# Two gated feed-forwards around gated-delta and state-space token mixing, with norms

A Trainium2 kernel in Tile, and a series of changes to it. Each change is traced through the code, then its result is given.

The kernel runs a feed-forward, a mixer of eight gated-delta heads and sixteen state-space heads, a second feed-forward and a final norm over 1024 tokens. The feed-forwards, and the input projections of the later delta heads, use seven-product block multiplication on operands split into high and low F32R parts, accumulated in PSUM. While the first feed-forward runs, the generator `win_units` is stepped by `next(side, None)` in `gate_up_all` and by `Down.prep`; it stores seven prepared weight units per chunk into `wu_scr`. The first `NESTED` heads take plain weight tiles through `w_seq` and `next_w`, and the others read `wu_scr` back through `unit_load` into four slots. Tile orders reads and writes by the tracked tiles and hands out each tag's slots.

## The inputs

The reference program's inputs, by name, type and shape:

~~~text
x: float32 [1, 1024, 1024]
ffn1_norm: float32 [1, 1024]
ffn1_w_gate: float32 [1, 1024, 2816]
ffn1_w_up: float32 [1, 1024, 2816]
ffn1_w_down: float32 [1, 2816, 1024]
mix_norm: float32 [1, 1024]
w_in: float32 [1, 1024, 6688]
gdn_conv_w: float32 [1, 4, 3072]
gdn_a_log: float32 [1, 8]
gdn_dt_bias: float32 [1, 8]
gdn_norm_w: float32 [1, 128]
ssm_conv_w: float32 [1, 4, 1536]
ssm_conv_b: float32 [1, 1536]
ssm_a_log: float32 [1, 16]
ssm_dt_bias: float32 [1, 16]
ssm_d: float32 [1, 16]
ssm_norm_w: float32 [1, 1024]
w_out: float32 [1, 2048, 1024]
ffn2_norm: float32 [1, 1024]
ffn2_w_gate: float32 [1, 1024, 2816]
ffn2_w_up: float32 [1, 1024, 2816]
ffn2_w_down: float32 [1, 2816, 1024]
final_norm: float32 [1024]
~~~

## The kernel

This version passes the check below. Parts that the changes do not touch are left out, as marked.

~~~python
from contextlib import ExitStack, nullcontext
import numpy as np
import concourse.bacc as bacc
import concourse.bass as bass
import concourse.tile as tile
from concourse import bass_utils, mybir
from concourse._compat import with_exitstack
from concourse.masks import make_identity
F32 = mybir.dt.float32
F32R = mybir.dt.float32r
I32 = mybir.dt.int32
BF16 = mybir.dt.bfloat16
AF = mybir.ActivationFunctionType
ALU = mybir.AluOpType
AX = mybir.AxisListType
PSUM = bass.MemoryType.PSUM
DRAM = bass.MemoryType.DRAM
P = 128
L = 1024
D = 1024
NB = L // P
NK = D // P
D_FF = 2816
NF2 = D_FF // 256
EPS = 1e-6
GH = 8
SH = 16
NG = GH + SH
DOWN_STEPS = [(i, min(2, NF2 - i)) for i in range(0, NF2, 2)]
COL_Q, COL_K, COL_V, COL_GZ = 0, 1024, 2048, 3072
COL_BA = 4096
COL_SZ = 4112
COL_XS = 5136
COL_B = 6160
COL_C = 6416
COL_DT = 6672
NEG = -1.0e30
# ... lines 38 to 44 left out
):
    nc = tc.nc
    V, A, G, T = nc.vector, nc.scalar, nc.gpsimd, nc.tensor
    ps = ctx.enter_context(tc.tile_pool(name="ps", bufs=1, space=PSUM))
    dram = ctx.enter_context(tc.tile_pool(name="dram", bufs=1, space=DRAM))
    const = ctx.enter_context(tc.tile_pool(name="const", bufs=1))
    wp = ctx.enter_context(tc.tile_pool(name="wp", bufs=2))
    ha = ctx.enter_context(tc.tile_pool(name="ha", bufs=1, reuse_waits="tile"))
    PS_BUFS = {"pj": 3, "mx": 2, "sc": 2, "oo": 1}
    def psum(tag):
        return ps.tile([P, 512], F32, name="ps_" + tag, tag=tag, bufs=PS_BUFS[tag])
    x_v = x[0].rearrange("(b p) d -> p b d", p=P)
    out_v = out[0].rearrange("(b p) d -> p b d", p=P)
    x_scr = dram.tile([P, NB, D], F32, name="x_scr")
    z_scr = [dram.tile([P, L], F32, name=f"z_scr{i}") for i in range(GH)]
    hid_scr = [{(m, i): dram.tile([P, c, 512], F32, name=f"hid_scr{n}_{m}_{i}")
                for m in range(1, 8) for i, c in DOWN_STEPS} for n in range(2)]
    g_scr = dram.tile([NG, L], F32, name="g_scr")
    wu_scr = [dram.tile([P, 7, 2, 512], F32, name=f"wu_scr{i}") for i in range(2 * (GH - 3))]
    t_scr = {m: dram.tile([P, 2, 4, 512], F32, name=f"t_scr{m}") for m in (4, 5, 6, 7)}
    mix_scr = [dram.tile([P, NB, 256], F32, name=f"mix_scr{i}") for i in range(4)]
    ssm_scr = [dram.tile([P, 2, L], F32, name=f"ssm_scr{i}") for i in range(4)]
    ident = const.tile([P, P], F32, name="ident")
    make_identity(nc, ident)
    triu = const.tile([P, P], F32, name="triu")
# ... lines 70 to 72 left out
    ones = const.tile([P, P], F32, name="ones")
    G.memset(ones, 1.0)
    cols = const.tile([P, 96 + 48 + 12 + 9 + 24], F32, name="cols")
# ... lines 76 to 80 left out
    def load_cols(pool):
        st = pool.tile([96, P], F32, name="colst", tag="q")
        st2 = pool.tile([93, P], F32, name="colst2", tag="q")
# ... lines 84 to 94 left out
    def rsqrt_into(pool, y, v, tag):
# ... lines 96 to 98 left out
        t = pool.tile([P, n], F32, name="rs_t", tag=tag)
# ... lines 100 to 103 left out
    def mm3(o, wh, wl, mh, ml, first, last):
        T.matmul(o, lhsT=wh, rhs=mh, start=first, stop=False)
        T.matmul(o, lhsT=wh, rhs=ml, start=False, stop=False)
        return T.matmul(o, lhsT=wl, rhs=mh, start=False, stop=last)
    def wsplit(pool, st, tag):
        sh = list(st.shape)
        hi = pool.tile(sh, F32R, name="whi" + tag, tag="whi" + tag)
        lo = pool.tile(sh, F32R, name="wlo" + tag, tag="wlo" + tag)
        for j in range(2):
            if sh[1] < NK:
                n = sh[1] // 2
                sl = (slice(None), slice(j * n, (j + 1) * n))
            else:
                sl = (slice(None), slice(None), slice(j * P, (j + 1) * P))
            A.copy(out=hi[sl], in_=st[sl])
            V.tensor_tensor(out=lo[sl], in0=st[sl], in1=hi[sl].bitcast(F32), op=ALU.subtract)
        return hi, lo
    def load_cols_w(w, c0, c1=None):
        st = wp.tile([P, NK, 256], F32, name="wst", tag="wst")
# ... lines 123 to 129 left out
    def load_rows_w(pool, w, r0, tag):
        st = wp.tile([P, 2, D], F32, name="wst", tag="wst")
        nc.sync.dma_start(out=st, in_=w[r0:r0 + 256].rearrange("(c p) d -> p c d", p=P))
        return wsplit(pool, st, tag)
    def blocks(pool, name):
        t = [pool.tile([P, D], F32, name=name, tag=f"x{b}") for b in range(NB)]
        return t
    def rms_stats(pool, xt, b0, nb, junk):
        ss = pool.tile([P, nb], F32, name="ss")
        for i in range(nb):
            A.activation(out=junk, in_=xt[b0 + i], func=AF.Square, accum_out=ss[:, i:i + 1])
        v = pool.tile([P, nb], F32, name="ssv")
        V.tensor_scalar(out=v, in0=ss, scalar1=1.0 / D, scalar2=EPS, op0=ALU.mult, op1=ALU.add)
        r = pool.tile([P, nb], F32, name="rstd")
        rsqrt_into(pool, r, v, "rst")
        return r
    def normalise(half, pool, xt, tags=None, jtag=None):
        junk = (pool.tile([P, D], BF16, name="junk", tag="q") if jtag is None else
                ha.tile([P, D], BF16, name="junk", tag=jtag))
        r = rms_stats(pool, xt, half * 4, 4, junk)
        xns = []
        for i in range(4):
# ... lines 152 to 154 left out
            else:
                if i % 2 == 0:
                    xn2 = hbp[0].tile([P, 2, D], F32, name="xn", tag=tags[i // 2])
# ... lines 158 to 164 left out
    def normalise_pairs(pool, xt, jtag):
        junk = ha.tile([P, 2, D], BF16, name="junk2", tag=jtag)
        sums = [pool.tile([P, 2], F32, name="ss") for _ in range(2)]
# ... lines 168 to 172 left out
        for i in range(2):
            v = pool.tile([P, 2], F32, name="ssv")
            V.tensor_scalar(out=v, in0=sums[i], scalar1=1.0 / D, scalar2=EPS, op0=ALU.mult, op1=ALU.add)
            r = pool.tile([P, 2], F32, name="rstd")
# ... lines 177 to 182 left out
    def transposed(xns, k):
        pt = psum("sc")
        for i in range(4):
            T.transpose(pt[:, i * P:(i + 1) * P], xns[i][:, k * P:(k + 1) * P], ident)
        return pt
    hbp = []
    def new_ht():
        return ([ha.tile([P, 2, L], F32R, name="hhi", tag=f"h{i}") for i in range(4)],
                [ha.tile([P, 2, L], F32R, name="hlo", tag=f"h{i + 4}") for i in range(4)])
    def hsl(h, k, s):
        return h[k // 2][:, k % 2, s]
    def norm_ht(half, xns, wcol, hhi, hlo):
        ts = slice(half * 512, (half + 1) * 512)
        for k in range(NK):
            pt = transposed(xns, k)
            m = A.mul(out=hsl(hhi, k, ts), in_=pt, mul=wcol[:, k:k + 1])
            V.scalar_tensor_tensor(out=hsl(hlo, k, ts), in0=pt, scalar=wcol[:, k:k + 1],
                                   in1=hsl(hhi, k, ts).bitcast(F32), op0=ALU.mult, op1=ALU.subtract)
        return m
    def split2(hi, lo, src):
        return (A.copy(out=hi, in_=src),
                V.tensor_tensor(out=lo, in0=src, in1=hi.bitcast(F32), op=ALU.subtract))
    def split(hi, lo, src):
        return split2(hi, lo, src)[1]
    B_TAGS = {2: (ha, "h0", "h1"), 4: (ha, "h2", "h3"), 7: (ha, "h4", "h5"), 6: (ha, "h6", "h7"),
              3: (None, "b0", "b1"), 1: (None, "b2", "b3"), 5: (None, "b4", "b5")}
    def b_op(H, m):
        if m not in H:
            pool, th, tl = B_TAGS[m]
            pool = pool or hbp[0]
            H[m] = (pool.tile([P, 4, 512], F32R, name=f"bh{m}", tag=th),
                    pool.tile([P, 4, 512], F32R, name=f"bl{m}", tag=tl))
        return H[m]
    def b_first(pool, x0, wcol, H, r11):
        for k in range(4):
            A.mul(out=r11[:, k], in_=transposed(x0, k), mul=wcol[:, k:k + 1])
            split(b_op(H, 2)[0][:, k], b_op(H, 2)[1][:, k], r11[:, k])
            t = pool.tile([P, 512], F32, name="bs4", tag="q")
# ... lines 221 to 223 left out
    def b_second(pool, x0, x1, wcol, H, r11, r22, between):
        def operand(m, k, f):
            t = pool.tile([P, 512], F32, name="bs", tag="q")
            f(t)
            return split2(b_op(H, m)[0][:, k], b_op(H, m)[1][:, k], t)
        def scaled(pt, kx, other, op):
            return lambda t: V.scalar_tensor_tensor(out=t, in0=pt, scalar=wcol[:, kx:kx + 1], in1=other,
                                                    op0=ALU.mult, op1=op)
# ... lines 232 to 245 left out
    A_GROUPS = ((3, 2, 1, 5), (4, 7, 6))
    def a_load(w, p):
        raw = wp.tile([P, NK, 256], F32, name="wst", tag="wst")
        nc.sync.dma_start(out=raw, in_=w.rearrange("(k p) c -> p k c", p=P)[:, :, p * 256:(p + 1) * 256])
        return raw
    def a_ops(pool, *prods):
        hi = wp.tile([P, 4, 4, P], F32R, name="ah", tag="whi")
        lo = wp.tile([P, 4, 4, P], F32R, name="al", tag="wlo")
        for i, (raw, m, ops) in enumerate(prods):
# ... lines 255 to 258 left out
            if isinstance(v, tuple):
                t = pool.tile([P, 4, P], F32, name="as", tag="q")
# ... lines 261 to 265 left out
    A_START = (((0, 2), (0, 4), (1, 2), (1, 4)), ((0, 3), (1, 3), (0, 6), (1, 6)),
               ((0, 5), (1, 5), (0, 7), (1, 7)), ((0, 1), (1, 1)))
    def a_start(pool, raws, ops, n):
        a_ops(pool, *((raws[j], m, ops[j]) for j, m in A_START[n]))
    def prod(H, bank, ops, m, first):
        (wh, wl), (bh, bl) = ops[m], H[m]
        for k in range(4):
            a, z = first and k == 0, k == 3
            T.matmul(bank, lhsT=wh[:, k], rhs=bh[:, k], start=a, stop=False, skip_group_check=True)
            T.matmul(bank, lhsT=wh[:, k], rhs=bl[:, k], start=False, stop=False, skip_group_check=True)
            T.matmul(bank, lhsT=wl[:, k], rhs=bh[:, k], start=False, stop=z, skip_group_check=True)
    def open_bank(H, st, c, m, t, tag=None):
        bank = st[c] = psum(tag or {"c12": "pj", "c21": "mx", "c11": "pj", "c22": "oo"}[c])
        prod(H, bank, st, m, True)
        if t is not None:
            A.copy(out=t, in_=bank)
            st[f"m{m}"] = t
    def first_products(pool, H, ops):
        for st in ops:
            open_bank(H, st, "c21", 2, pool.tile([P, 512], F32, name="m2f"))
            prod(H, st["c21"], st, 4, False)
        for st in ops:
            open_bank(H, st, "c12", 3, pool.tile([P, 512], F32, name="m3", tag="q"))
    def gate_up_all(pool, H, w_gate, w_up, scr, raws, ops, last, work, tail, side):
        todo = [(p, w) for p in range(NF2) for w in (w_gate, w_up)]
        loads = todo[4:]
        def wtile(gate, name):
            return work.tile([P, 512], F32, name=name, tag="sg" if gate else "mu", bufs=8 if gate else 3)
        def next_load():
            raws.pop(0)
            if loads:
                pn, wn = loads.pop(0)
                raws.append(a_load(wn, pn))
# ... lines 299 to 306 left out
        def gated(o, bank, j):
            if j == 0:
                return A.activation(out=o, in_=bank, func=AF.Silu)
            return V.tensor_tensor(out=o, in0=bank, in1=o, op=ALU.mult)
        with tc.issue_after(last[0].ins), tc.issue_after(last[1].ins):
            for j, st in enumerate(ops):
# ... lines 313 to 316 left out
                if j == 0:
                    gated(s12, st["c12"], 0)
                    silu = gated(s21, st["c21"], 0)
                    grp = a_ops(pool, *((raws[0], m, nxt[0]) for m in A_GROUPS[0]))
        with tc.issue_after(silu.ins), tc.issue_after(grp[0].ins), tc.issue_after(grp[1].ins):
            grp = a_ops(pool, *((raws[0], m, nxt[0]) for m in A_GROUPS[1]))
        next_load()
        with tc.issue_after(grp[1].ins):
            gated(s12, ops[1]["c12"], 1)
            gated(s21, ops[1]["c21"], 1)
# ... lines 327 to 331 left out
        def first_hid(after):
            with tc.issue_after(after[1].ins):
                for j, st in enumerate(ops):
# ... lines 335 to 337 left out
                    if j == 0:
                        A.activation(out=pp, in_=pp, func=AF.Silu)
                        A.activation(out=r, in_=r, func=AF.Silu)
                        s11, s22 = pp, r
                V.tensor_tensor(out=s11, in0=pp, in1=s11, op=ALU.mult)
# ... lines 343 to 345 left out
        for i, (p, w) in enumerate(todo):
# ... lines 347 to 352 left out
            def prep(grp):
                if nxt:
                    made = a_ops(pool, *((raws[0], m, nxt[0]) for m in A_GROUPS[grp]))
                    if i == 2 and grp == 0:
                        first_hid(made)
                    with ExitStack() as pins:
                        if i == 4:
                            for e in made:
                                pins.enter_context(tc.issue_after(e.ins))
                        for _ in range(0 if i < 4 else 1 + grp):
                            next(side, None)
                elif tail:
                    tail.pop(0)()
                if raws and grp == 1:
                    next_load()
            def wt(name):
                return wtile(gate, name)
            open_bank(H, st, "c12", 3, pool.tile([P, 512], F32, name="m3", tag="q"))
# ... lines 371 to 380 left out
            if gate:
                s12, s21 = wt("sg12"), wt("sg21")
                A.activation(out=s12, in_=st["c12"], func=AF.Silu)
                A.activation(out=s21, in_=st["c21"], func=AF.Silu)
            else:
                s11, s12, s21, s22 = sg
                V.tensor_tensor(out=s12, in0=st["c12"], in1=s12, op=ALU.mult)
# ... lines 388 to 393 left out
            if gate:
                A.activation(out=pp, in_=pp, func=AF.Silu)
                A.activation(out=r, in_=r, func=AF.Silu)
                sg = pp, s12, s21, r
            else:
                V.tensor_tensor(out=s11, in0=pp, in1=s11, op=ALU.mult)
                V.tensor_tensor(out=s22, in0=r, in1=s22, op=ALU.mult)
                hid_store(work, scr, p, s12, s22, s11, s21)
    HID_OPS = {1: (0, 3, ALU.add), 2: (2, 3, ALU.add), 3: (0,), 4: (3,), 5: (0, 1, ALU.add),
               6: (2, 0, ALU.subtract), 7: (1, 3, ALU.subtract)}
    W_OPS = {1: (0, 3, ALU.add), 2: (0,), 3: (1, 3, ALU.subtract), 4: (2, 0, ALU.subtract), 5: (3,),
             6: (0, 1, ALU.add), 7: (2, 3, ALU.add)}
    DOWN_ORDER = (3, 2, 5, 4, 1, 6, 7)
    BANKS_A, BANKS_B = ("pj", "pj", "pj", "oo"), ("sc", "sc", "mx", "mx")
    def hid_store(work, scr, p, *blk):
        for m in DOWN_ORDER:
            x, *y = HID_OPS[m]
            t = blk[x]
            if y:
                t = work.tile([P, 512], F32, name="hs", tag="hs", bufs=5)
# ... lines 414 to 416 left out
    class Down:
        def __init__(self, w_down, scr, tail):
# ... lines 419 to 421 left out
            self.todo = [(m, i, n) for m in DOWN_ORDER for i, n in DOWN_STEPS]
            self.ready, self.cnt = [], 0
            self.keep = {}
            self.side = iter(())
        def block(self, m, blk, i, n, raw):
# ... lines 427 to 429 left out
            else:
                if m == first and i % 4 == 0:
                    self.keep[blk, i // 4] = ha.tile([P, 2, 2, 512], F32, name=f"keep{blk}", tag=tags[i // 4])
# ... lines 433 to 437 left out
        def prep(self):
            if self.cnt % 5 not in (0, 3):
                next(self.side, None)
            if not self.todo:
                return
            m, i, n = self.todo.pop(0)
            c, self.cnt = self.cnt, self.cnt + 1
            raw = wp.tile([P, 2, 2, 512], F32, name="wst", tag="wst")
            x, *y = W_OPS[m]
            src = self.block(m, x, i, n, raw[:, 0])
            other = self.block(m, y[0], i, n, raw[:, 1]) if y else None
            hraw = hbp[0].tile([P, 2, 512], F32, name="hraw", tag=f"b{3 + c % 3}")
            nc.sync.dma_start(out=hraw[:, 0:n], in_=self.scr[m, i])
            if y:
                V.tensor_tensor(out=raw[:, 0, 0:n], in0=src, in1=other, op=y[1])
                src = raw[:, 0, 0:n]
            w = wp.tile([P, 2, 2, 512], F32R, name="wd", tag=("whi", "wlo")[c % 2])
            th = "b3" if self.tail > 3 and not self.todo else f"b{c % 3}"
            h = hbp[0].tile([P, 2, 2, 512], F32R, name="hid", tag=th)
            split(h[:, 0, 0:n], h[:, 1, 0:n], hraw[:, 0:n])
            self.last = split2(w[:, 0, 0:n], w[:, 1, 0:n], src)
            self.ready.append((h, w, n))
    def down_all(dtmp, xt, x_src, dn, before_last, first_done, early, done):
        def temps(name, pool, tags):
            ts = [pool.tile([P, 2, 512], F32, name=name, tag=tag) for tag in tags]
            return [ts[i // 2][:, i % 2] for i in range(4)]
        def product(bank, h, w, n, i, first, last):
            bs = slice(i * P, (i + 1) * P)
            for k in range(n):
                hh, hl, wh, wl = h[:, 0, k, bs], h[:, 1, k, bs], w[:, 0, k], w[:, 1, k]
                T.matmul(bank, lhsT=hh, rhs=wh, start=first and k == 0, stop=False, skip_group_check=True)
                T.matmul(bank, lhsT=hh, rhs=wl, start=False, stop=False, skip_group_check=True)
                m = T.matmul(bank, lhsT=hl, rhs=wh, start=False, stop=last and k == n - 1, skip_group_check=True)
            return m
        def acc(o, bank, other=None, scale=0.5):
            V.scalar_tensor_tensor(out=o, in0=bank, scalar=scale, in1=o if other is None else other,
                                   op0=ALU.mult, op1=ALU.add)
        def half(ts):
            return [xt[4 - 4 * (ts // 2) + i][:, ts % 2 * 512:(ts % 2 + 1) * 512] for i in range(4)]
# ... lines 477 to 480 left out
        for m in DOWN_ORDER:
# ... lines 482 to 484 left out
            if m in fresh:
                cur[fresh[m]] = [psum(t) for t in (BANKS_A if fresh[m] == "A" else BANKS_B)]
            banks = cur["A" if m in (3, 5, 1, 7) else "B"]
            steps = []
            for s, (_, n) in enumerate(DOWN_STEPS):
                h, w, _ = dn.ready.pop(0)
                dn.prep()
                if m == 7 and not dn.todo and before_last:
                    before_last.pop()()
                steps.append((h, w, n, s))
                if m == 7 and end - dn.tail < s < end:
                    continue
                for i in range(4):
                    with tc.issue_after(mm.ins) if i and len(steps) > 1 else nullcontext():
                        for h, w, n, z in steps:
                            mm = product(banks[i], h, w, n, i, m in fresh and z == 0, z == end)
                    if m == 7 and s == end:
                        acc(x11[i], banks[i])
                        done(i)
# ... lines 504 to 539 left out
    for h in range(3):
# ... lines 541 to 543 left out
    def prefetch():
        if w_seq:
            w_ready.append(load_cols_w(win, *w_seq.pop(0)))
    def next_w():
        w = w_ready.pop(0)
        prefetch()
        return w
    NESTED, UP_CHUNKS = 3, 7
    IN_ORDER = (1, 6, 2, 5, 7, 3, 4)
    win_v = win.rearrange("(k p) c -> p k c", p=P)
    def win_units(raws, chunks):
        for c in chunks:
            raw = raws.tile([P, 2, NK, P], F32, name="wraw")
            for j, c0 in enumerate(((COL_K, COL_Q), (COL_V, COL_GZ))[c % 2]):
                nc.sync.dma_start(out=raw[:, j], in_=win_v[:, :, c0 + (c // 2 + NESTED) * P:c0 + (c // 2 + NESTED + 1) * P])
            a11, a12, a21, a22 = (raw[:, j, 4 * i:4 * i + 4].rearrange("p k c -> p (k c)")
                                  for j in range(2) for i in range(2))
            def unit(m, src):
                parts = [raws.part(dt) for dt in (F32R, F32R)]
                split(*parts, src)
                for i, t in enumerate(parts):
                    nc.sync.dma_start(out=wu_scr[c][:, IN_ORDER.index(m), i], in_=t.bitcast(F32))
            def summed(x, y, op):
                t = raws.tmp.tile([P, 512], F32, name="wsum", tag="m2f")
                V.tensor_tensor(out=t, in0=x, in1=y, op=op)
                return t
            yield
            unit(1, a11)
            yield
            unit(2, a12)
            yield
            unit(4, a22)
            s1 = summed(a21, a22, ALU.add)
            yield
            unit(5, s1)
            yield
            s2 = summed(s1, a11, ALU.subtract)
            unit(6, s2)
            yield
            unit(3, summed(a12, s2, ALU.subtract))
            yield
            unit(7, summed(a11, a21, ALU.subtract))
    class RawPool:
        def __init__(self, pool, tmp, parts):
            self.pool, self.tmp, self.parts = pool, tmp, parts
        def tile(self, shape, dt, name):
            return self.pool.tile(shape, dt, name=name)
        def part(self, dt):
            if self.parts:
                return self.pool.tile([P, 512], dt, name="wunit", bufs=4)
            return self.tmp.tile([P, 512], dt, name="wunit", tag="q")
    gates_w = []
    def load_gates_w():
        gw = wp.tile([P, NK, 64], F32R, name="gw", tag="wst")
        gates_w.append(gw)
        st = wp.tile([P, NK, 32], F32, name="gst", tag="wst")
# ... lines 600 to 604 left out
    def ffn_pools(c):
        hbp[:] = [c.enter_context(tc.tile_pool(name="hb", bufs=1, reuse_waits="tile"))]
        return c.enter_context(tc.tile_pool(name="np", bufs=1, reuse_waits="tile"))
    class NormPool:
        def __init__(self, pool):
            self.pool = pool
        def tile(self, shape, dt, name, tag=None, bufs=None):
            tag = tag or name
            return self.pool.tile(shape, dt, name=name, tag=tag, bufs=bufs or (4 if tag == "q" else 2))
    def start_rest(pool, H, w_gate, w_up, raws, ops):
        def f(n):
            if n == 0:
                first_products(pool, H, ops)
            a_start(pool, raws, ops, 2 + n)
            if n == 1:
                raws[:] = [a_load(w, 1) for w in (w_gate, w_up)]
        return f
    def gate_up_phase(n, npool, H, w_gate, w_up, w_down, raws, ops, last):
        dn = Down(w_down, hid_scr[n], (2, 4)[n])
        with tc.tile_pool(name=f"work{n}", bufs=1, side="right", reuse_waits="tile") as work:
            with tc.tile_pool(name=f"side{n}", bufs=1, reuse_waits="tile") as sp:
# ... lines 626 to 630 left out
    with ExitStack() as c1:
        npool = NormPool(ffn_pools(c1))
        H = {}
        with tc.tile_pool(name="x1", bufs=1, side="right", reuse_waits="tile") as xp, \
                tc.tile_pool(name="keep", bufs=1, side="right", reuse_waits="tile") as kp:
# ... lines 636 to 646 left out
            r11, r22 = (kp.tile([P, 4, 512], F32, name=f"keepx{i}") for i in range(2))
# ... lines 648 to 654 left out
        xp = c1.enter_context(tc.tile_pool(name="x1b", bufs=1, side="right", reuse_waits="tile"))
        xt = blocks(xp, "xtb")
        h2 = []
        def norm_first():
            h2.extend(new_ht())
            for b in range(4):
                nc.sync.dma_start(out=x_scr[:, b], in_=xt[b])
            norm_ht(0, normalise(0, npool, xt), nrm[1], *h2)
        ss = const.tile([P, 8], F32, name="ss2")
        xns = []
        def square(i, dh):
            junk = npool.tile([P, 512], BF16, name="junk", tag="q")
            A.activation(out=junk, in_=xt[4 + i][:, dh * 512:(dh + 1) * 512], func=AF.Square,
                         accum_out=ss[:, 4 * dh + i:4 * dh + i + 1])
        def norm_second(i):
# ... lines 670 to 673 left out
            v = npool.tile([P, 2], F32, name="ssv")
            V.tensor_tensor(out=v, in0=ss[:, i - 1:i + 1], in1=ss[:, 3 + i:5 + i], op=ALU.add)
            V.tensor_scalar(out=v, in0=v, scalar1=1.0 / D, scalar2=EPS, op0=ALU.mult, op1=ALU.add)
            r = npool.tile([P, 2], F32, name="rstd")
            rsqrt_into(npool, r, v, "rst")
            xn = hbp[0].tile([P, 2, D], F32, name="xn", tag=("b3", "b0")[i // 2])
# ... lines 680 to 684 left out
        def before_last():
            load_gates_w()
            prefetch()
        with tc.tile_pool(name="dtmp0", bufs=1, reuse_waits="tile") as dtmp, \
                tc.tile_pool(name="side", bufs=1, reuse_waits="tile") as sp:
# ... lines 690 to 693 left out
    gp = cm.enter_context(tc.tile_pool(name="gates", bufs=1, reuse_waits="tile"))
    def proj_half(hi, lo, j, half):
        cs = slice(j * P, (j + 1) * P)
        ts = slice(half * 512, (half + 1) * 512)
        p = psum("pj")
        for k in range(NK):
            mm3(p, hi[:, k, cs], lo[:, k, cs], hsl(hhi, k, ts), hsl(hlo, k, ts), k == 0, k == NK - 1)
        return p
    def proj_z(zts):
        w = next_w()
        for j in range(2):
            for half in range(2):
                A.activation(out=zts[j][:, half * 512:(half + 1) * 512], in_=proj_half(*w, j, half),
                             func=AF.Silu)
    def conv_taps(pre, cw, c, dst):
        for t in range(3):
            V.scalar_tensor_tensor(out=dst, in0=pre[:, t:t + L], scalar=cw[:, t, c:c + 1], in1=dst,
                                   op0=ALU.mult, op1=ALU.add)
    def conv_silu(pool, w, j, cw, c, dst, bias=None, between=None):
        pre = gp.tile([P, 1028], F32, name="pre")
# ... lines 714 to 725 left out
    beta = gp.tile([P, NB, GH], F32, name="beta")
    dtn = gp.tile([P, NB, SH], F32, name="dtn")
    ngc = gp.tile([P, NB, NG], F32, name="ngc")
    egt = gp.tile([P, NB, NG], F32, name="egt")
    wend = gp.tile([P, NB, NG], F32, name="wend")
    negeg = gp.tile([P, NB, GH], F32, name="negeg")
    dxe = gp.tile([P, NB, SH], F32, name="dxe")
    d_bc = gp.tile([P, SH], F32, name="d_bc")
    nc.sync.dma_start(out=d_bc, in_=ssm_d[0].partition_broadcast(P))
    dcol = gp.tile([P, 8], F32, name="dcol")
# ... lines 736 to 740 left out
    s1 = cs_.enter_context(tc.tile_pool(name="ssm1", bufs=1, reuse_waits="tile"))
    s2p = cs_.enter_context(tc.tile_pool(name="ssm2", bufs=2, reuse_waits="tile"))
    with tc.tile_pool(name="gtmp", bufs=1, side="right", reuse_waits="tile") as tp:
        bias = tp.tile([P, NG], F32, name="gbias")
        nc.sync.dma_start(out=bias[:, 0:GH], in_=gdn_dt_bias[0].partition_broadcast(P))
        nc.sync.dma_start(out=bias[:, GH:NG], in_=ssm_dt_bias[0].partition_broadcast(P))
        alog = tp.tile([P, NG], F32, name="alog")
# ... lines 748 to 750 left out
        gsb = gp.tile([64, L], F32, name="gsb", tag="xst", bufs=2)
        def gate_proj(half):
            ts = slice(half * 512, (half + 1) * 512)
            p = psum("pj")
            for k in range(NK):
                T.matmul(p[0:64], lhsT=gw[:, k], rhs=hsl(hhi, k, ts), start=(k == 0), stop=False)
                T.matmul(p[0:64], lhsT=gw[:, k], rhs=hsl(hlo, k, ts), start=False, stop=(k == NK - 1))
            A.copy(out=gsb[:, ts], in_=p[0:64])
        with tc.issue_after(last_h.ins):
            wa = next_w()
        bt = gp.tile([P, L], F32, name="bt", tag="xst", bufs=2)
# ... lines 762 to 766 left out
        glo = tp.tile([P, NB, 32], F32, name="glo", tag="q")
        A.copy(out=glo, in_=ptv[:, :, 32:64])
        gt = tp.tile([P, NB, 32], F32, name="gt")
        V.tensor_tensor(out=gt, in0=ptv[:, :, 0:32], in1=glo, op=ALU.add)
        e1 = tp.tile([P, NB, GH], F32, name="e1")
# ... lines 772 to 774 left out
        av = tp.tile([P, NB, NG], F32, name="av")
        V.tensor_tensor(out=av, in0=gt[:, :, GH:32],
                        in1=bias.unsqueeze(1).to_broadcast([P, NB, NG]), op=ALU.add)
        sp = tp.tile([P, NB, NG], F32, name="sp")
        s = tp.tile([P, NB, NG], F32, name="s")
        s2 = tp.tile([P, NB, NG], F32, name="s2")
        q = tp.tile([P, NB, NG], F32, name="q")
# ... lines 782 to 795 left out
        g = tp.tile([P, NB, NG], F32, name="g", tag="s")
# ... lines 797 to 803 left out
        gc = tp.tile([P, NB, NG], F32, name="gc", tag="s2")
# ... lines 805 to 814 left out
        grow = s2p.tile([NG, L], F32, name="grow", tag="md", bufs=4)
# ... lines 816 to 821 left out
    def causal(t, reps):
        G.affine_select(out=t, in_=t, compare_op=ALU.is_ge, fill=NEG, base=0,
                        pattern=[[0, r] for r in reps] + [[1, P]], channel_multiplier=-1)
    def token_sums(pool, sq, dst):
# ... lines 826 to 829 left out
        row = pool.tile([P, 256], F32, name="row", tag="fx")
        A.copy(out=row, in_=p[:, 0:256])
        scr = dram.tile([4, 256], F32, name="row_scr", bufs=2)
        nc.sync.dma_start(out=scr, in_=row[0:P:32])
        nc.sync.dma_start(out=dst, in_=scr.rearrange("j (c p) -> p (j c)", p=P))
    def token_operands(k):
        b11, b12, b21, b22 = ([hsl(t, k + 4 * i, slice(j * 512, (j + 1) * 512)).bitcast(F32) for t in (hhi, hlo)]
                              for i in range(2) for j in range(2))
        def put(m, t):
            hi = tt.tile([P, 512], F32R, name="thi")
            lo = tt.tile([P, 512], F32R, name="tlo")
            split(hi, lo, t)
            for i, part in enumerate((hi, lo)):
                nc.sync.dma_start(out=t_scr[m][:, i, k], in_=part.bitcast(F32))
        def step(t, x, y, op):
            V.tensor_tensor(out=t, in0=x, in1=y, op=op)
        t = tt.tile([P, 512], F32, name="tsum")
# ... lines 847 to 860 left out
    tt = cs_.enter_context(tc.tile_pool(name="tokens", bufs=1, side="right", reuse_waits="tile"))
    rstd_g = []
    for un in range(4):
        grp = un // 2
        if un % 2 == 0:
            if grp > 0:
                wa = next_w()
                bt = gp.tile([P, L], F32, name="bt", tag="xst", bufs=2)
                conv_silu(s1, wa, 0, cw_s, 8 + grp, bt, bias=cb_s[:, 8 + grp:9 + grp])
            ct = s1.tile([P, L], F32, name="ct")
            conv_silu(s1, wa, 1, cw_s, 10 + grp, ct, bias=cb_s[:, 10 + grp:11 + grp])
            bn = s1.tile([P, NB, P], F32, name="bn")
            cbt = s1.tile([P, NB, P], F32, name="cbt")
# ... lines 874 to 887 left out
        for j in range(2):
            xs_t = (gp if j else s1).tile([P, L], F32, name="xs", tag="xst", bufs=2)
# ... lines 890 to 893 left out
        def bc2(t, b0):
            return t[:, b0:b0 + 2, hs4].unsqueeze(3).to_broadcast([P, 2, 4, 64])
        zts = [s2p.tile([P, L], F32, name="zt", tag=f"zt{j}") for j in range(2)]
# ... lines 897 to 899 left out
        for b0 in range(0, NB, 2):
# ... lines 901 to 906 left out
            for name, lst, sc in (("xdt", xdts, bc2(dtn, b0)), ("xe", xes, bc2(dxe, b0))):
                t = s1.tile([P, 2, 256], F32, name=name, tag=name, bufs=4)
# ... lines 909 to 912 left out
        def state():
# ... lines 914 to 916 left out
            sn = s2p.tile([P, 256], F32, name="sn2", bufs=5)
# ... lines 918 to 926 left out
        def decays(b):
            md = s2p.tile([P, 4, 2, P], F32, name="md", bufs=4)
# ... lines 929 to 931 left out
            cte = s2p.tile([P, 4, 2, P], F32, name="cte")
# ... lines 933 to 945 left out
        for b0 in range(0, NB, 4):
# ... lines 947 to 950 left out
            def head_mm(py, b, i, w, rhs):
                hp, c = slice(i % 2 * 64, i % 2 * 64 + 64), b % 2
                m = T.matmul(py[hp, i // 2 * 256 + c * P:i // 2 * 256 + (c + 1) * P],
                             lhsT=w[:, i * 64:(i + 1) * 64], rhs=rhs[:, i, c],
                             start=(b // 2, i % 2) not in began, stop=False, skip_group_check=True)
                began.add((b // 2, i % 2))
                return m
            def inter(n, c, *heads):
                b, py, _, cte, _ = pairs[n]
                if sts[b + c] is not None:
                    for i in heads:
                        m = head_mm(py, b + c, i, sts[b + c], cte)
                    return m
            first = inter(1, 1, 0)
            tc.add_manual_dep(first.ins, pairs[1][4].ins.name, mybir.DependencyInfo(
# ... lines 966 to 980 left out
        for j in range(2):
            V.tensor_tensor(out=zts[j], in0=xst[j], in1=zts[j], op=ALU.mult)
            nc.sync.dma_start(out=ssm_scr[un][:, j], in_=zts[j])
            if un % 2 == 0 and j == 0:
                sq = s1.tile([P, L], F32, name="sq")
# ... lines 986 to 989 left out
        if un % 2 == 1:
            sv = const.tile([P, NB], F32, name=f"sv{grp}")
            token_sums(s1, sq, sv)
            V.tensor_scalar(out=sv, in0=sv, scalar1=1.0 / 512.0, scalar2=EPS, op0=ALU.mult, op1=ALU.add)
            rg = const.tile([P, NB], F32, name=f"rg{grp}")
# ... lines 995 to 997 left out
    def out_load(grp):
        nat = natp.tile([P, NB, 256], F32, name="nat")
        nc.sync.dma_start(out=nat, in_=mix_scr[grp])
        zg = natp.tile([P, 2, L], F32, name="zg")
        for j in range(2):
            nc.sync.dma_start(out=zg[:, j], in_=z_scr[2 * grp + j])
        return nat, zg
# ... lines 1005 to 1016 left out
    def ssm_prep(n, mh, ml):
        y = wp.tile([P, 2, L], F32, name="nat", tag="wst")
        nc.sync.dma_start(out=y, in_=ssm_scr[n])
        for j in range(2):
            ssm_split(n, j, y, mh, ml)
    def ssm_split(n, j, y, mh, ml):
        wcol = nw[:, 1 + 2 * n + j:2 + 2 * n + j]
        A.mul(out=mh[:, j], in_=y[:, j], mul=wcol)
        V.scalar_tensor_tensor(out=ml[:, j], in0=y[:, j], scalar=wcol, in1=mh[:, j].bitcast(F32),
                               op0=ALU.mult, op1=ALU.subtract)
    def group_prep(n):
        w = load_rows_w(wp, w_out[0], (4 + n) * 256, "")
        m = out_bufs[1][n % 2 * 2:n % 2 * 2 + 2]
        ssm_prep(n, *m)
        return w, m
    def group_tile(n, b, dh, w, m):
# ... lines 1033 to 1039 left out
        if n == 0:
            moved.append(A.mul(out=o, in_=p, mul=r))
        else:
            V.scalar_tensor_tensor(out=o, in0=p, scalar=r, in1=o, op0=ALU.mult, op1=ALU.add)
        return last
    FIRST_TILES = 4
    out_bufs, ready0, moved = [], [], []
    def out_start():
        out_bufs.append([ha.tile([P, 2, D], F32, name="xa", tag=f"h{i}") for i in range(4)])
        out_bufs.append([ha.tile([P, 2, L], F32R, name="mtt", tag=f"h{i + 4}") for i in range(4)])
        x = wp.tile([P, 2, D], F32, name="x0", tag="whi")
        y = wp.tile([P, 2, L], F32, name="y0", tag="wlo")
        G.dma_start(out=x, in_=w_out[0][D:D + 256].rearrange("(c p) d -> p c d", p=P))
        G.dma_start(out=y, in_=ssm_scr[0])
        w = [natp.tile([P, 2, D], F32R, name="w0", tag=t) for t in ("nat", "zg")]
# ... lines 1055 to 1061 left out
    def unit_load(s):
        if s < 7 * len(wu_scr):
            c, i = divmod(s, 7)
            u = slots[s % 4]
            nc.sync.dma_start(out=u.bitcast(F32), in_=wu_scr[c][:, i])
            units.append((s, u))
    def unit_prod(bank, m, first):
        s, u = units.pop(0)
        bh, bl = H_IN[m]
        for k in range(4):
            wh, wl = (u[:, i, k * P:(k + 1) * P] for i in range(2))
            T.matmul(bank, lhsT=wh, rhs=bh[k], start=first and k == 0, stop=False, skip_group_check=True)
            T.matmul(bank, lhsT=wh, rhs=bl[k], start=False, stop=False, skip_group_check=True)
            T.matmul(bank, lhsT=wl, rhs=bh[k], start=False, stop=k == 3, skip_group_check=True)
        unit_load(s + 4)
    def chunk(d0, d1):
        lo, hi = slice(0, 512), slice(512, L)
        def plus(o, bank, other):
            return V.tensor_tensor(out=o, in0=bank, in1=other, op=ALU.add)
# ... lines 1081 to 1097 left out
        return copy
    def conv_from(pre, c, dst):
        A.mul(out=dst, in_=pre[:, 3:3 + L], mul=cw_g[:, 3, c:c + 1])
        conv_taps(pre, cw_g, c, dst)
    def first_token_tiles():
        H_IN[7] = []
        for i, tag in enumerate(("nat", "zg")):
            t = natp.tile([P, 4, 512], F32R, name="t3", tag=tag)
            nc.sync.dma_start(out=t.bitcast(F32), in_=t_scr[7][:, i])
            H_IN[7].append([t[:, k] for k in range(4)])
    def token_tile(m):
        H_IN[m] = []
        for i, tag in enumerate(("whi", "wlo")):
            t = wp.tile([P, 4, 512], F32R, name=f"t{m}", tag=tag)
            nc.sync.dma_start(out=t.bitcast(F32), in_=t_scr[m][:, i])
            H_IN[m].append([t[:, k] for k in range(4)])
    def first_units():
        for i in range(2):
            t = wp.tile([P, 2, 2, 512], F32R, name="wunits", tag="wst")
            slots.extend(t[:, j] for j in range(2))
        for s in range(4):
            unit_load(s)
    def other_token_tiles():
        for m, k0, j in ((1, 0, 0), (2, 4, 0), (3, 4, 1), (5, 0, 1)):
            H_IN[m] = [[hsl(t, k0 + k, slice(j * 512, (j + 1) * 512)) for k in range(4)] for t in (hhi, hlo)]
        for i, t in enumerate((hhi, hlo)):
            for j in range(2):
                nc.sync.dma_start(out=t[j][:, :, 512:L].bitcast(F32), in_=t_scr[5][:, i, 2 * j:2 * j + 2])
        token_tile(4)
    slots, H_IN = [], {}
    cn = ExitStack()
    natp = cn.enter_context(tc.tile_pool(name="natp", bufs=1, side="right", reuse_waits="tile"))
    first_token_tiles()
    with ExitStack() as cg:
        g1 = cg.enter_context(tc.tile_pool(name="gdn1", bufs=1, reuse_waits="tile"))
        g2 = cg.enter_context(tc.tile_pool(name="gdn2", bufs=2, reuse_waits="tile"))
        def k_part(h, kt):
            tk = g2.tile([P, NB], F32, name="tk")
            br2 = g2.tile([P, NB], F32, name="br2")
            kd = g1.tile([P, NB, P], F32, name="kd", bufs=2)
            for half in range(2):
# ... lines 1139 to 1142 left out
                for i in range(4):
                    b = half * 4 + i
                    jd = g1.tile([P, P], BF16, name="jd")
                    A.activation(out=jd, in_=pt[:, i * P:(i + 1) * P], func=AF.Square, accum_out=tk[:, b:b + 1])
                    if h == GH - 1:
                        V.tensor_scalar(out=kd[:, b], in0=pt[:, i * P:(i + 1) * P],
                                        scalar1=wend[:, b, h:h + 1], scalar2=None, op0=ALU.mult)
                    else:
                        A.mul(out=kd[:, b], in_=pt[:, i * P:(i + 1) * P], mul=wend[:, b, h:h + 1])
            V.tensor_scalar(out=tk, in0=tk, scalar1=EPS, scalar2=None, op0=ALU.add)
# ... lines 1153 to 1155 left out
        def decays(h):
            qe = g2.tile([P, L], F32, name="qe")
            dt = g2.tile([P, NB, P], F32, name="dt")
# ... lines 1159 to 1164 left out
        for h in range(GH):
            hl = h % 2
            if h < GH - 1:
                qe, dt = decays(h)
            qt = gp.tile([P, L], F32, name="qt", tag="xst", bufs=2)
            kt = g2.tile([P, L], F32, name="kt", bufs=3)
            vt_ = g1.tile([P, L], F32, name="vt_")
            if h < NESTED:
# ... lines 1173 to 1175 left out
                wa = next_w()
                if h == NESTED - 1:
                    first_units()
                    token_tile(6)
                pre = gp.tile([P, 1028], F32, name="pre")
                G.memset(pre[:, 0:3], 0.0)
                zc = g1.tile([P, L], F32, name="zc", tag="zc")
                for half in (1, 0):
                    ts = slice(half * 512, (half + 1) * 512)
                    A.copy(out=pre[:, 3 + half * 512:3 + (half + 1) * 512], in_=proj_half(*wa, 0, half))
                    A.activation(out=zc[:, ts], in_=proj_half(*wa, 1, half), func=AF.Silu)
                conv_from(pre, 16 + h, vt_)
                A.activation(out=vt_, in_=vt_, func=AF.Silu)
                if h == NESTED - 1:
                    other_token_tiles()
            else:
                if h == NESTED:
                    pre, pre_q = gp.tile([P, 1028], F32, name="pre"), g1.tile([P, 1028], F32, name="pre2")
# ... lines 1194 to 1198 left out
                zc = g1.tile([P, L], F32, name="zc", tag="zc")
# ... lines 1200 to 1224 left out
            u = g2.tile([P, NB, P], F32, name="u")
# ... lines 1226 to 1244 left out
            fs_u = dram.tile([4, NB, 32, 32], F32, name="fs_u", bufs=2)
# ... lines 1246 to 1248 left out
            vr = g2.tile([P, NB, P], F32, name="vr")
            ssq = g2.tile([P, NB], F32, name="ssq")
            rin = g2.tile([P, NB], F32, name="rin")
            rsqrt_into(g2, rin, tk, "rst")
            V.tensor_tensor(out=rin, in0=rin, in1=tk, op=ALU.mult)
            qsq = g1.tile([P, L], F32, name="qsq", tag="zc")
            A.activation(out=qsq, in_=qt, func=AF.Square)
            token_sums(g1, qsq, ssq)
            cq = g2.tile([P, NB], F32, name="cq")
# ... lines 1258 to 1267 left out
            fs_x = dram.tile([4, NB, 32, 32], F32, name="fs_x", bufs=2)
            fu = g1.tile([P, 32, 32], F32, name="fu")
            for q in range(4):
                nc.sync.dma_start(out=fu[32 * q:32 * q + 32], in_=fs_u.rearrange("j b s l -> (j b) s l"))
            fx = g1.tile([P, 8, 32], F32, name="fx")
            ft = g1.tile([P, 80], F32, name="ft")
# ... lines 1274 to 1286 left out
            lv = g1.tile([P, 3, 256], F32, name="lv")
            xd, xtr, mt = (lv[:, i].rearrange("p (b l) -> p b l", b=NB) for i in range(3))
            lv2 = g1.tile([P, 2, NB, 64], F32, name="lv2", tag="fu")
# ... lines 1290 to 1327 left out
            for b in range(NB):
                bs = slice(b * P, (b + 1) * P)
                rr = vr[:, b]
                if st is not None:
                    p1 = psum("sc")
                    T.matmul(p1[:, 0:P], lhsT=kt[:, bs], rhs=st, start=True, stop=True)
                    rr = g2.tile([P, P], F32, name="rr")
# ... lines 1335 to 1338 left out
                vn = g2.tile([P, P], F32, name="vn")
# ... lines 1340 to 1344 left out
                if b < NB - 1:
                    p3 = psum("sc")
                    T.matmul(p3[:, 0:P], lhsT=kd[:, b], rhs=vn, start=True, stop=True)
                    sn = g2.tile([P, P], F32, name="sn")
# ... lines 1349 to 1355 left out
            sso = g2.tile([P, NB], F32, name="sso")
            for b in range(NB):
                jk = g2.tile([P, P], BF16, name="jk2", bufs=1)
                A.activation(out=jk, in_=vr[:, b], func=AF.Square, accum_out=sso[:, b:b + 1])
            V.scalar_tensor_tensor(out=sso, in0=sso, scalar=1.0 / P, in1=cq, op0=ALU.mult, op1=ALU.add)
            co = g2.tile([P, NB], F32, name="co")
# ... lines 1362 to 1368 left out
    xp2 = c2.enter_context(tc.tile_pool(name="x2", bufs=1, side="right", reuse_waits="tile"))
    xt2 = blocks(xp2, "xt2")
    xa, mtt = out_bufs
    def out_w(pr, dh):
        st = wp.tile([P, 4, 512], F32, name="wst", tag="wst")
# ... lines 1374 to 1378 left out
        wh = pool.tile([P, 4, 512], F32R, name="whd", tag=th)
        wl = pool.tile([P, 4, 512], F32R, name="wld", tag=tl)
# ... lines 1381 to 1384 left out
    def pair_prep(n, g, ms, loaded=None):
        if n == 0:
            m = mtt[2 * g:2 * g + 2]
        else:
            m = [hbp[0].tile([P, 2, L], F32R, name="mt2", tag=f"b{2 * g + i}") for i in range(2)]
        out_prep(*(loaded or out_load(2 * n + g)), *m)
        ms.append(m)
# ... lines 1392 to 1438 left out
    H = {}
    for b in range(NB):
# ... lines 1441 to 1443 left out
        if b == 5:
            x0 = normalise(0, npool, xt2, jtag="h6")
            r11, r22 = (natp.tile([P, 4, 512], F32, name="keepx", tag=t) for t in ("nat", "zg"))
# ... lines 1447 to 1452 left out
    xp2 = ctx.enter_context(tc.tile_pool(name="x2b", bufs=1, side="right", reuse_waits="tile"))
    xt2 = blocks(xp2, "xt2b")
    ss = const.tile([P, 8], F32, name="ss4")
    xw, rows = [], []
    def finish_first():
        wrow = ha.tile([P, D], F32, name="wrow", tag="h7")
        rows.append(wrow)
        xw.extend(ha.tile([P, 2, D], F32, name="xw", tag=f"h{i}") for i in range(2))
        nc.sync.dma_start(out=wrow, in_=final_norm.partition_broadcast(P))
        junk = npool.tile([P, D], BF16, name="junk", tag="q")
        r = rms_stats(npool, xt2, 0, 4, junk)
        rows.append(r)
    def part(i, dh):
        ds = slice(dh * 512, (dh + 1) * 512)
        junk = npool.tile([P, 512], BF16, name="junk", tag="q")
        A.activation(out=junk, in_=xt2[4 + i][:, ds], func=AF.Square, accum_out=ss[:, 4 * dh + i:4 * dh + i + 1])
        V.tensor_tensor(out=xw[i // 2][:, i % 2, ds], in0=xt2[4 + i][:, ds], in1=rows[0][:, ds], op=ALU.mult)
# ... lines 1470 to 1479 left out
    def finish(i):
        part(i, 0)
        v = npool.tile([P, 1], F32, name="ssv")
        V.scalar_tensor_tensor(out=v, in0=ss[:, i:i + 1], scalar=1.0 / D, in1=ss[:, 4 + i:5 + i],
                               op0=ALU.mult, op1=ALU.add)
        r = npool.tile([P, 1], F32, name="rstd")
# ... lines 1486 to 1491 left out
    with tc.tile_pool(name="dtmp1", bufs=1, reuse_waits="tile") as dtmp:
        down_all(dtmp, xt2, x_scr, dn, [between], finish_first, lambda i: None, finish)
NAMES = ["x", "ffn1_norm", "ffn1_w_gate", "ffn1_w_up", "ffn1_w_down", "mix_norm", "w_in",
# ... lines 1495 to 1497 left out
def kernel(**inputs):
# ... lines 1499 to 1502 left out
    for n in NAMES:
        a = arrays[n]
        t = nc.dram_tensor(f"in_{n}_dram", a.shape, mybir.dt.from_np(a.dtype), kind="ExternalInput")
        aps[n] = t.ap()
        feed[f"in_{n}_dram"] = a
    o = nc.dram_tensor("out_0_dram", arrays["x"].shape, F32, kind="ExternalOutput")
# ... lines 1509 to 1513 left out
~~~

## The check

Each version is built for the chip and then run in the instruction-level simulator with its race detector on. The run must end, and the outputs must be finite and agree with the reference within bounds. A version can fail by a data race (a PSUM bank conflict among them), a semaphore race, a deadlock, NaN or inf, wrong values, a read of memory that it has not written, or a refusal by the build. The simulator fills memory that was never written with NaN and refuses most reads of bytes that still belong to an earlier tile. Tile gives a tile its slot at its first write; tiles of one tag take their slots in the order in which the code first writes them, while other ready work may be reordered; a deadlock over slots is found when the kernel is built.

## Change 1, to the kernel above

~~~diff
--- before.py
+++ after.py
@@ -60,7 +60,7 @@
     hid_scr = [{(m, i): dram.tile([P, c, 512], F32, name=f"hid_scr{n}_{m}_{i}")
                 for m in range(1, 8) for i, c in DOWN_STEPS} for n in range(2)]
     g_scr = dram.tile([NG, L], F32, name="g_scr")
-    wu_scr = [dram.tile([P, 7, 2, 512], F32, name=f"wu_scr{i}") for i in range(2 * (GH - 3))]
+    wu_scr = [dram.tile([P, 7, 2, 512], F32, name=f"wu_scr{i}") for i in range(2 * (GH - 4))]
     t_scr = {m: dram.tile([P, 2, 4, 512], F32, name=f"t_scr{m}") for m in (4, 5, 6, 7)}
     mix_scr = [dram.tile([P, NB, 256], F32, name=f"mix_scr{i}") for i in range(4)]
     ssm_scr = [dram.tile([P, 2, L], F32, name=f"ssm_scr{i}") for i in range(4)]
@@ -436,7 +436,7 @@
             nc.sync.dma_start(out=t, in_=self.wv[:, blk // 2, i:i + n, blk % 2 * 512:(blk % 2 + 1) * 512])
             return t
         def prep(self):
-            if self.cnt % 5 not in (0, 3):
+            if self.cnt % 2:
                 next(self.side, None)
             if not self.todo:
                 return
@@ -537,7 +537,7 @@
             w_seq.append((COL_B + un // 2 * P, COL_C + un // 2 * P))
         w_seq.append((COL_XS + un * 256, None))
         w_seq.append((COL_SZ + un * 256, None))
-    for h in range(3):
+    for h in range(4):
         w_seq.append((COL_Q + h * P, COL_K + h * P))
         w_seq.append((COL_V + h * P, COL_GZ + h * P))
     w_ready = []
@@ -548,7 +548,7 @@
         w = w_ready.pop(0)
         prefetch()
         return w
-    NESTED, UP_CHUNKS = 3, 7
+    NESTED, UP_CHUNKS = 4, 6
     IN_ORDER = (1, 6, 2, 5, 7, 3, 4)
     win_v = win.rearrange("(k p) c -> p k c", p=P)
     def win_units(raws, chunks):
~~~

The change gives four heads to the nested path, shrinks `wu_scr` to eight chunks, six of them in gate/up, and steps `Down.side` on odd `cnt`. Two things are to be checked: whether both phases' steps write every `wu_scr` unit that `unit_load` reads, and whether `w_seq`, `next_w` and the `wp` slots serve the fourth head before `first_units` and `token_tile(6)`.

Seven `yield`s per chunk, with `unit(7, ...)` after the last, make 7c + 1 calls for c chunks. Gate/up steps `side` 1 + 2 times for each `i` from 4 to 20, 51 calls against 43 for six chunks. In `Down.prep`, `cnt` 0 to 41 has 21 odd values; the two `dn.prep` calls ahead of the loop cost only `cnt` 1, so 20 remain against 15 for two chunks. `unit_load` stops at 7 × 8 = 56, and `c // 2 + NESTED` names heads 4 to 7, two chunks each. Every unit read is stored.

`for h in range(4)` appends eight pairs, two per nested head. At `h == NESTED - 1` the `next_w()` printed there takes the eighth, and `prefetch` finds `w_seq` empty, so no further `wst` load follows. `first_units` fills the two `wst` slots. `token_tile(6)` takes one `whi` and one `wlo` of two each, beside those of `wa`; `token_tile(4)` comes after the four `proj_half` calls that read `wa`.

Verdict: it passes the check.

Result: the version passed the check.

## Change 2, to the kernel above

~~~diff
--- before.py
+++ after.py
@@ -436,7 +436,7 @@
             nc.sync.dma_start(out=t, in_=self.wv[:, blk // 2, i:i + n, blk % 2 * 512:(blk % 2 + 1) * 512])
             return t
         def prep(self):
-            if self.cnt % 5 not in (0, 3):
+            if self.cnt % 2:
                 next(self.side, None)
             if not self.todo:
                 return
@@ -548,7 +548,7 @@
         w = w_ready.pop(0)
         prefetch()
         return w
-    NESTED, UP_CHUNKS = 3, 7
+    NESTED, UP_CHUNKS = 3, 6
     IN_ORDER = (1, 6, 2, 5, 7, 3, 4)
     win_v = win.rearrange("(k p) c -> p k c", p=P)
     def win_units(raws, chunks):
~~~

The change lowers `UP_CHUNKS` from 7 to 6 and makes `Down.prep` step `side` only on odd `cnt`. Two things are to be checked: whether the odd-`cnt` steps carry the four chunks left to the down phase through their last `wu_scr` store, and whether the steps in `gate_up_all` complete the first six chunks.

One chunk of `win_units` has seven `yield`s and stores unit 7 only after the last, so four chunks need 4 × 7 + 1 = 29 calls. `self.todo` has 7 × 6 = 42 entries, and `cnt` rises only when an entry is popped. `if self.cnt % 2:` is true for the 21 odd values from 1 to 41. Once `todo` is empty `cnt` stays 42, which is even, so the remaining calls step nothing. Call 15 loads the raw tile of chunk 8, calls 16 to 21 store at most its units 1, 2, 4, 5, 6 and 3, and unit 7 would need call 22. Chunk 8 stays incomplete and chunk 9 is never begun.

In `gate_up_all`, `i` from 4 to 20 gives 17 × 3 = 51 calls, and six chunks need 43, so chunks 0 to 5 are complete.

`unit_load` counts `s` upward to 69. Unit 7 of chunk 8 is at `IN_ORDER.index(7)` = 4, which is `s` = 60, and chunk 9 starts only at 63. The load from `wu_scr[8]` is issued first and brings in unwritten bytes.

Verdict: it produces NaN or inf.

Result: the version produced NaN or inf.

~~~text
NonfiniteError: wu_scr8_171 has 131072 nan elements, 100%
~~~

## Change 3, to the kernel above

~~~diff
--- before.py
+++ after.py
@@ -1099,6 +1099,7 @@
     def conv_from(pre, c, dst):
         A.mul(out=dst, in_=pre[:, 3:3 + L], mul=cw_g[:, 3, c:c + 1])
         conv_taps(pre, cw_g, c, dst)
+        A.activation(out=dst, in_=dst, func=AF.Silu)
     def first_token_tiles():
         H_IN[7] = []
         for i, tag in enumerate(("nat", "zg")):
@@ -1118,12 +1119,12 @@
         for s in range(4):
             unit_load(s)
     def other_token_tiles():
-        for m, k0, j in ((1, 0, 0), (2, 4, 0), (3, 4, 1), (5, 0, 1)):
+        for m, k0, j in ((1, 0, 0), (2, 4, 0), (3, 4, 1), (4, 0, 1)):
             H_IN[m] = [[hsl(t, k0 + k, slice(j * 512, (j + 1) * 512)) for k in range(4)] for t in (hhi, hlo)]
         for i, t in enumerate((hhi, hlo)):
             for j in range(2):
-                nc.sync.dma_start(out=t[j][:, :, 512:L].bitcast(F32), in_=t_scr[5][:, i, 2 * j:2 * j + 2])
-        token_tile(4)
+                nc.sync.dma_start(out=t[j][:, :, 512:L].bitcast(F32), in_=t_scr[4][:, i, 2 * j:2 * j + 2])
+        token_tile(5)
     slots, H_IN = [], {}
     cn = ExitStack()
     natp = cn.enter_context(tc.tile_pool(name="natp", bufs=1, side="right", reuse_waits="tile"))
~~~

The change adds a SiLU to the end of `conv_from` and exchanges the places of token operands 4 and 5 in `other_token_tiles`. Two things are to be checked: whether each convolution output, `vt_` included, passes through SiLU exactly once across `conv_from` and its callers, and whether `H_IN[4]` and `H_IN[5]` each hold their own `t_scr` data when `unit_prod` reads them.

`conv_from` now ends in `A.activation(out=dst, in_=dst, func=AF.Silu)`. In the nested branch, heads 0 to 2, `conv_from(pre, 16 + h, vt_)` is followed by the unchanged line `A.activation(out=vt_, in_=vt_, func=AF.Silu)`. Both work in place on the same tile, so the value rows of these heads become SiLU of SiLU. A convolution result of 1.0 should give 0.731; the second pass turns it into 0.731 × 0.675 = 0.493. The map is not linear, so no common factor relates the two.

In `other_token_tiles`, `H_IN[4]` names k = 0 to 3, second half, of `hhi` and `hlo`. The two DMAs per tensor fill exactly `t[j][:, :, 512:L]`, j = 0 and 1, from `t_scr[4]`. `token_tile(5)` loads `t_scr[5]` into a `whi` and a `wlo` tile and sets `H_IN[5]`. Each operand keeps its own data, so only the storage is exchanged.

The fault is therefore the doubled SiLU: every number stays finite, but at least these three heads mix wrong values into the output.

Verdict: it gives wrong values.

Result: the version gave wrong values.

~~~text
output 0 (1, 1024, 1024): relative error 6.087e-02 (under 2e-2 is asked for); farthest at (0, 654, 146): -22.206485748291016 for -1.0791157484054565
~~~
